# A change to a kernel

A Trainium2 kernel in raw Bass. Each change is traced through the code before it is run; then its result is given, and at the end why.

## The inputs

From the reference program:

~~~python
D_MODEL = 1024
BATCH = 1
SEQ = 256
DEPTH = 2
GRID_W = 64
CTX_LEN = 256
RET_HEADS = 4
RET_DK = 128
RET_DV = 256
RET_CHUNK = 128
RET_GAMMA_EXP0 = 5
NA_HEADS = 8
NA_DH = 64
NA_KH_MAX = 8
NA_KW = 16
FOU_GROUPS = 4
FOU_DG = 128
N_BRANCH = 3
D_FF = 2816
ROPE_BASE = 10000.0
LN_EPS = 1e-6
RET_QK_W = RET_HEADS * RET_DK
RET_V_W = RET_HEADS * RET_DV
NA_W = NA_HEADS * NA_DH
FOU_W = FOU_GROUPS * FOU_DG
SPLIT_SIZES = (RET_QK_W, RET_QK_W, RET_V_W, RET_V_W, NA_W, NA_W, NA_W, FOU_W, N_BRANCH * D_MODEL)
SPLIT_POINTS = tuple(sum(SPLIT_SIZES[:i + 1]) for i in range(len(SPLIT_SIZES) - 1))
D_IN = sum(SPLIT_SIZES)
DEEPNORM_ALPHA = (2 * DEPTH) ** 0.25
DEEPNORM_BETA = (8 * DEPTH) ** -0.25
kernel_name = 'hybrid_retention_natten_fnet_prefix_trunk'
~~~

The reference program's inputs, by name, type and shape:

~~~text
x: float32 [1, 256, 1024]
c: float32 [1, 1024]
ctx: float32 [1, 256, 1024]
c_ctx: float32 [1024]
ada_w: float32 [2, 1024, 9216]
ada_b: float32 [2, 9216]
ln_w: float32 [2, 3, 1024]
ln_b: float32 [2, 3, 1024]
ffa_w1: float32 [2, 1024, 2816]
ffa_w3: float32 [2, 1024, 2816]
ffa_w2: float32 [2, 2816, 1024]
mix_w_in: float32 [2, 1024, 8192]
ret_decay_logit: float32 [2, 2, 4]
ret_gn_w: float32 [2, 1024]
ret_gn_b: float32 [2, 1024]
ret_w_out: float32 [2, 1024, 1024]
na_rpb: float32 [2, 8, 15, 31]
na_w_out: float32 [2, 512, 1024]
fou_w_out: float32 [2, 512, 1024]
mix_w_o: float32 [2, 1024, 1024]
ffb_w1: float32 [2, 1024, 2816]
ffb_w3: float32 [2, 1024, 2816]
ffb_w2: float32 [2, 2816, 1024]
~~~

## The kernel

This version passes the check below. Parts that the changes do not touch are left out, as marked.

~~~python
from contextlib import ExitStack
import concourse.bass as bass
from concourse import mybir
F32 = mybir.dt.float32
F32R = mybir.dt.float32r
ALU = mybir.AluOpType
ACT = mybir.ActivationFunctionType
AXX = mybir.AxisListType.X
P = 128
D = 1024
KD = D // P
SEQ = CTX = 256
TOK = SEQ + CTX
NT = TOK // P
LT = SEQ // P
DEPTH = 2
FF = 2816
KF = FF // P
GRID_W = 64
ROWS = SEQ // GRID_W
RH, DK, DV = 4, 128, 256
NH, DH = 8, 64
FG = 4
RPB_R, RPB_C = 15, 31
TAB = 128
EPS = 1e-6
ALPHA = float((2 * DEPTH) ** 0.25)
# ... lines 28 to 33 stand in the diff
ADA_IT = 6
FFN_IT = KF // 2
SUBS = 3 * DEPTH
# ... lines 37 to 59 left out
def trunk(nc, io, out):
    AT = plan()
    END = AT["end"]
    ctx = ExitStack()
    with ctx:
        def sem(name):
            return ctx.enter_context(nc.semaphore(name))
        def sb(name, shape, dt=F32, scope=ctx):
            return scope.enter_context(nc.sbuf_tensor(name, shape, dt))
        ps = ctx.enter_context(nc.psum_tensor("ps", [P, 8, 512], F32))
        x = sb("x_res", [P, NT, D])
        raw = sb("raw", [P, RING, UN])
        wh = sb("wh", [P, RING, UN], F32R)
# ... lines 73 to 83 stand in the diff
        ropeC = sb("ropeC", [P, SEQ])
        ropeS = sb("ropeS", [P, SEQ])
        dft_d = sb("dft_d", [P, 2 * P])
# ... lines 87 to 93 stand in the diff
        lgt = sb("lgt", [P, DEPTH * 2 * RH])
        small = sb("small", [P, 8, DEPTH * 2 * RH])
        c2 = sb("c2", [P, 2, KD])
# ... lines 97 to 108 left out
        with Scope() as ffn:
            ffn.tag = "_f"
            g = sb("g", [P, KF, TOK], scope=ffn)
            T_ffn = transition(ffn)
            pad = T_ffn[3][0:NH * RPB_R, 0, 0:DEPTH * TAB].rearrange("p (l c) -> p l c", l=DEPTH)
        with Scope() as mix:
            rgz = sb("rgz", [P, KD, TOK], scope=mix)
            with Scope() as s:
                s.tag = "_m"
                T_mix = transition(s)
# ... lines 119 to 146 left out
        tab = nc.dram_tensor("rpb_table", [DEPTH, NH, RPB_R, TAB], F32).ap()
        loaded = [sem(f"loaded{i}") for i in range(RING)]
        w_rounded, w_split, unit_done = sem("w_rounded"), sem("w_split"), sem("unit_done")
# ... lines 150 to 158 stand in the diff
        stage_hi, stage_lo = sem("stage_hi"), sem("stage_lo")
        in_copied, rv_copied, nv_copied = sem("in_copied"), sem("rv_copied"), sem("nv_copied")
        rg_sig, rg_silu = sem("rg_sig"), sem("rg_silu")
        rope_mm, rope_done = sem("rope_mm"), sem("rope_done")
        dec_arg, dec_exp, dec_ready = sem("dec_arg"), sem("dec_exp"), sem("dec_ready")
        r_score, r_prob, r_out, r_copied, r_mean, r_cent, r_sq, r_var, r_vare, r_rstd, r_diag, r_spread, r_fin = [
            sem(n) for n in ("r_score", "r_prob", "r_out", "r_copied", "r_mean", "r_cent", "r_sq", "r_var", "r_vare", "r_rstd", "r_diag", "r_spread", "r_fin")]
        f_one, f_onec, f_two, f_hi, f_lo = [sem(n) for n in ("f_one", "f_onec", "f_two", "f_hi", "f_lo")]
        bias_in = [sem(f"bias_in{i}") for i in range(2)]
# ... lines 168 to 171 left out
        g_sig, g_sum = sem("g_sig"), sem("g_sum")
        dve_step, pool_step = sem("dve_step"), sem("pool_step")
        stored, slot_granted = sem("stored"), sem("slot_granted")
        def tiles(i):
            return NT if i < SUBS - 2 else LT
        def htiles(i):
            return NT if i < SUBS - 1 else LT
        def post0(i):
# ... lines 180 to 185 stand in the diff
            return TOK if l < DEPTH - 1 else SEQ
        ffns = [i for i in range(SUBS) if i % 3 != 1]
        def ff0(i):
# ... lines 189 to 195 left out
        f_items = [[(gr, s) for gr in range(FG) for s in range(2 if l < DEPTH - 1 else 1)] for l in range(DEPTH)]
        r0 = [0, len(r_items[0])]
# ... lines 198 to 203 stand in the diff
            return sum(streams(j) for j in range(i))
        def key_n(item):
            return TOK if item[1] == 0 else CTX
        def loop(eng, n):
            if n == 1:
                class One:
                    def __enter__(self):
                        return 0
                    def __exit__(self, *a):
                        return False
                return One()
            return eng.Fori(0, n)
        block = ctx.enter_context(nc.Block())
        @block.sync
        def _(sp):
# ... lines 219 to 232 left out
            sp.dma_start(c2[:, 0, :], io["c"].rearrange("a (k p) -> p (a k)", p=P), allow_slow_non_contiguous=True).then_inc(c_in, 16)
            sp.dma_start(c2[:, 1, :], io["c_ctx"].rearrange("(k p) -> p k", p=P), allow_slow_non_contiguous=True).then_inc(c_in, 16)
            for j in range(ADA_U):
                unit(j, rows(io["ada_w"][0], 0, 512, 2 * j, 2 * j + 2))
# ... lines 237 to 243 stand in the diff
            for dst, name in ((flip, "k_flip"), (swap, "k_swap"), (ropeC, "k_rope_c"), (ropeS, "k_rope_s"),
                              (dft_d, "k_dft_d"), (dft_n, "k_dft_n"), (wmask, "k_wmask")):
                sp.dma_start(dst[:], io[name]).then_inc(const_in, 16)
            for l in range(DEPTH):
                sp.dma_start(gnw[:, l, :], io["ret_gn_w"][l].rearrange("(k p) -> p k", p=P), allow_slow_non_contiguous=True).then_inc(const_in, 16)
                sp.dma_start(gnb[:, l, :], io["ret_gn_b"][l].rearrange("(k p) -> p k", p=P), allow_slow_non_contiguous=True).then_inc(const_in, 16)
# ... lines 250 to 258 left out
            def ffn(i):
# ... lines 260 to 263 left out
                if i + 1 < SUBS:
                    with loop(sp, ADA_IT) as k:
                        ada = io["ada_w"][(i + 1) // 3]
# ... lines 267 to 327 left out
        def _(act):
            A = nc.scalar
            def rounded(u0, i=0, step=0):
                if u0 >= END:
                    return
                s = u0 % RING
                act.wait_ge(loaded[s], i * (16 * step // RING) + 16 * (u0 // RING + 1))
                if u0 >= RING:
# ... lines 336 to 346 stand in the diff
                                 bias=mv[:, 1, t, 3:4]).then_inc(pre_norm, 1)
                def modulate(t):
                    act.wait_ge(h_turned, pre0(i) + t + 1)
                    y = ps[:, 2 * t:2 * t + 2].rearrange("p a n -> p (a n)").rearrange("p (k n) -> p k n", k=KD)
                    s = t // LT
                    for k in range(KD):
                        ins = A.activation(tB[:, t, k * P:(k + 1) * P], y[:, k], ACT.Identity, scale=modT[:, 1, k, s:s + 1],
                                           bias=modT[:, 0, k, s:s + 1])
                    ins.then_inc(h_mod, 1)
                def round_h(t):
# ... lines 357 to 393 stand in the diff
                def sig(v, mt, k, step, j):
                    act.wait_ge(unit_done, k * step + (v + 1))
                    act.wait_ge(ff_mul, k * 2 + (mt + 1))
                    A.activation(T_ffn[3][:, j, 0:N], ps[:, 2 * j, 0:N], ACT.Sigmoid).then_inc(ff_sig, 1)
# ... lines 398 to 416 left out
            def load_bias(l, h):
                if h >= 2:
                    act.wait_ge(n_max, n0[l] + len(n_items[l]) // NH * (h - 1))
                for r in range(ROWS):
                    row = (l * NH + h) * RPB_R + 7 - r
                    src = bass.AP(tab.tensor, offset=row * TAB, ap=[[1, GRID_W], [TAB, ROWS], [1, GRID_W]])
# ... lines 423 to 538 left out
            A.activation(c2s[:], c2[:], ACT.Sigmoid).then_inc(c_sig, 1)
            act.wait_ge(c_silu, 1)
            act.wait_ge(tables_set, 1)
            for s in range(2):
# ... lines 543 to 554 stand in the diff
            act.wait_ge(tab_in, 16 * DEPTH)
            act.wait_ge(const_in, 16 * N_CONST)
            A.activation(small[:, 0], lgt[:], ACT.Abs).then_inc(lg_abs, 1)
            act.wait_ge(lg_abs, 1)
# ... lines 559 to 570 stand in the diff
            steps = [0]
            def link(ins):
                steps[0] += 1
                ins.then_inc(pool_step, 1)
                pool.wait_ge(pool_step, steps[0])
            def rstd(which, t, done):
                m = mv[:, which, t]
                link(G.tensor_scalar(m[:, 1:2], m[:, 1:2], EPS, None, ALU.add))
                ins = G.tensor_tensor(m[:, 2:3], m[:, 1:2], nhalf[:, 0:1], ALU.pow)
# ... lines 580 to 585 left out
            def norm(i, post, pre):
                npost, npre = tiles(i - 1) if post else 0, htiles(i) if pre else 0
                for t in range(max(npost, npre) + 1):
                    if t < npost:
                        pool.wait_ge(post_stat, post0(i - 1) + t + 1)
                        rstd(0, t, post_rstd)
                    if 1 <= t <= npre:
                        pool.wait_ge(pre_stat, pre0(i) + t)
                        rstd(1, t - 1, pre_rstd)
# ... lines 595 to 612 left out
        def _(dve):
            V = nc.vector
            steps = [0]
            def link(ins):
                steps[0] += 1
                ins.then_inc(dve_step, 1)
                dve.wait_ge(dve_step, steps[0])
            def f(ap):
                return ap.bitcast(F32)
            def split(u0, i=0, step=0):
                if u0 >= END:
                    return
                dve.wait_ge(w_rounded, i * step + (u0 + 1))
                s = u0 % RING
                V.tensor_tensor(wl[:, s, :], raw[:, s, :], f(wh[:, s, :]), ALU.subtract).then_inc(w_split, 1)
            def ada_add(s, gi, u_last, k=0, ustep=0):
                dve.wait_ge(mod_bias, 32 * (s + 1))
# ... lines 630 to 650 stand in the diff
                    dve.wait_ge(ln_in, 32 * i)
                def stats(src, which, t, done):
                    for k in range(2):
                        ins = V.bn_stats(st[:, which, t, 6 * k:6 * k + 6], src[:, k * 512:(k + 1) * 512])
                    link(ins)
# ... lines 656 to 662 stand in the diff
                def affine(t):
                    a = tA[:, t % 2]
                    dve.wait_ge(post_rstd, post0(i - 1) + t + 1)
                    link(V.scalar_tensor_tensor(out=a, in0=a, scalar=mv[:, 0, t, 0:1], in1=lnw[:], op0=ALU.subtract, op1=ALU.mult))
                    V.scalar_tensor_tensor(out=x[:, t], in0=a, scalar=mv[:, 0, t, 2:3], in1=lnb[:], op0=ALU.mult,
                                           op1=ALU.add).then_inc(x_ready, 1)
                    dve.wait_ge(x_ready, post0(i - 1) + t + 1)
                def rest(t):
# ... lines 671 to 713 stand in the diff
                def mul(v, mt, row, k, step, j):
                    sgb = T_ffn[3][:, j, 0:N]
                    split(v + 4, k, step)
                    dve.wait_ge(ff_sig, k * 2 + (mt + 1))
                    V.tensor_tensor(sgb, sgb, ps[:, 2 * j, 0:N], ALU.mult).then_inc(ff_gate, 1)
# ... lines 719 to 723 left out
                if i + 1 < SUBS:
                    with loop(dve, ADA_IT) as k:
                        for j in range(2):
                            mul(u + 4 * j, m + j, j, k, 8, j)
                            split(u + 4 * j + 6, k, 8)
                            split(u + 4 * j + 7, k, 8)
# ... lines 730 to 736 stand in the diff
                form_b(i, AT["w2", i], g, KF)
            def rope(l):
# ... lines 739 to 744 left out
            def retention(l):
# ... lines 746 to 768 left out
                def centre(t):
                    dve.wait_ge(r_mean, b + t + 1)
                    for a in range(2):
                        ins = V.tensor_tensor(ro[:, t % 2, a], ro[:, t % 2, a], ps[:, 6, 0:SEQ], ALU.subtract)
# ... lines 773 to 781 left out
                def finish(t):
# ... lines 783 to 786 left out
                    for a in range(2):
                        ins = V.tensor_tensor(o[:, a], o[:, a], ps[:, 7, 0:SEQ], ALU.mult)
# ... lines 789 to 840 left out
            def mixer(l):
# ... lines 842 to 844 left out
                for k0, n, w in ((0, 2, N), (2, 1, TOK), (3, 1, N)):
                    with loop(dve, n) as k:
                        for j in range(4):
                            row = 4 * k0 + j
                            dst = rgz[:, bass.ds(k * 4 + row, 1), 0:w] if n > 1 else kq[:, row - KD, 0:w]
# ... lines 850 to 902 left out
                with loop(dve, 2) as k:
                    for mm in range(4):
# ... lines 905 to 915 left out
                        for n, (w, bank) in enumerate(((1, 3), (2, 4))):
# ... lines 917 to 919 left out
                            dve.wait_ge(g_sum, k * 20 + (q + 2 + 2 * n))
                            V.tensor_tensor(z, z, sg[:, w, 0:N], ALU.add).then_inc(g_sum, 1)
                            dve.wait_ge(g_sum, k * 20 + (q + 3 + 2 * n))
                form_b(i, AT["wo", l], rgz, KD)
            dve.sem_inc(ff_mul, 2)
# ... lines 925 to 931 stand in the diff
                dve.wait_ge(c_hi, s + 1)
# ... lines 933 to 945 stand in the diff
            link(V.tensor_tensor(small[:, 2], small[:, 1], small[:, 3], ALU.mult))
            link(V.tensor_tensor(small[:, 3], small[:, 2], small[:, 2], ALU.mult))
            link(V.tensor_scalar(small[:, 4], small[:, 3], 1.0 / 15, None, ALU.mult))
# ... lines 949 to 964 left out
        def _(pe):
            T = nc.tensor
            def three(out, a, b, start, stop):
                T.matmul(out, a[0], b[0], start=start, stop=False)
                T.matmul(out, a[0], b[1], start=False, stop=False)
# ... lines 970 to 983 stand in the diff
                s = u % RING
                ready(u, k, step)
                if j == 0:
                    pe.wait_ge(ada_sum, (k if step else 0) + (group + 1))
                for a in range(2):
                    kt = 2 * j + a
# ... lines 990 to 1038 stand in the diff
                def pair(v, mt, j, k, step):
                    pe.wait_ge(ff_mul, k * 2 + (mt + 1))
                    form_a(v, 2 * j, src, N, k, step)
# ... lines 1042 to 1060 stand in the diff
                kt_per = UN // width_
                for k in range(n):
                    s = (u + k) % RING
                    ready(u + k)
                    for kk in range(kt_per):
                        kt = k * kt_per + kk
# ... lines 1067 to 1073 left out
            def retention(l):
# ... lines 1075 to 1084 left out
                def values(t):
# ... lines 1086 to 1089 left out
                    kts = list(range(NT) if s == 0 else range(LT, NT))
# ... lines 1091 to 1129 left out
            def attention(l):
# ... lines 1131 to 1148 left out
                def values(t):
# ... lines 1150 to 1155 left out
                    kts = list(range(NT) if s == 0 else range(LT, NT))
# ... lines 1157 to 1165 left out
                    if t >= 2:
                        values(t - 2)
            def mixer(l):
# ... lines 1169 to 1182 stand in the diff
                    pe.wait_ge(in_copied, c0 + 3 + 8 + k + 1)
                    if k >= 2:
                        pe.wait_ge(rope_done, 8 * l + k - 1)
                    T.matmul(ps[:, 5 + k % 2, 0:SEQ], swap[:], kq[:, k, 0:SEQ], start=True, stop=True).then_inc(rope_mm, 1)
                pe.wait_ge(in_copied, c0 + 3 + 16)
                pe.wait_ge(ada_sum, 1 + G0 + 4)
# ... lines 1189 to 1229 left out
                with loop(pe, 2) as k:
                    for mm in range(4):
# ... lines 1232 to 1238 left out
                        pe.wait_ge(g_sum, k * 20 + (smn + 4))
                        form_a(v + 3, 3, (ah, al), N, k, 20, kts=4, last=False)
                        form_a(v + 3, 4, (fh, fl), N, k, 20, kts=4, row=4)
# ... lines 1242 to 1269 stand in the diff
    k = {"k_ident": np.eye(P, dtype=f32)}
    flip = np.zeros((P, P), f32)
# ... lines 1272 to 1298 left out
    cq = GRID_W - 1 - np.arange(P) % GRID_W
    start = np.clip(cq - 8, 0, GRID_W - 16)
# ... lines 1301 to 1308 stand in the diff
                                                 qry + CTX - key, SEQ - qry + key], 1).astype(f32))
    return k
# ... lines 1311 to 1313 left out
def kernel(**inputs):
# ... lines 1315 to 1318 left out
    arrays, io = {}, {}
    both = [("na_fou_w_out", np.concatenate([inputs["na_w_out"], inputs["fou_w_out"]], axis=1))]
    for name, a in [(n, inputs[n]) for n in _INS] + both + list(constants().items()):
        a = np.ascontiguousarray(a)
        arrays[f"in_{name}"] = a
        io[name] = nc.dram_tensor(f"in_{name}", a.shape, mybir.dt.from_np(a.dtype), kind="ExternalInput").ap()
# ... lines 1325 to 1328 left out
~~~

## The check

Each version is built for the chip and then run in the instruction-level simulator with its race detector on. The run must end, and the outputs must be finite and agree with the reference within bounds. A version can fail by a data race, a semaphore race, a deadlock, NaN or inf, wrong values, a read of memory that it has not written, or a refusal by the build. The simulator fills memory that was never written with NaN and refuses most reads of bytes that still belong to an earlier tile. The race detector takes semaphore waits and drains, with what follows from them, as order. Queue order serves between TensorE's matmuls and transposes, except in the row-tile case below; on another engine it does not order a compute instruction's write after an earlier compute instruction's read, whatever the distance. It also counts as data races, when nothing orders them, two engines on one PSUM bank and 32-partition quadrant, reads included; two matmuls from different row tiles of one tiling mode into one bank and quadrant; and two Pool instructions in which different Q7 cores both read or both write the same 16 partitions, the cores being counted from each operand's start partition. A wait on an engine's compute instruction covers its earlier compute instructions. Most reads of SBUF or PSUM bytes last written under another tensor's name are refused, padding included.

## Change 1, to the kernel above

~~~diff
--- before.py
+++ after.py
@@ -28,6 +28,7 @@
 C_RQ, C_RK, C_RV, C_RG = 0, 512, 1024, 2048
 C_NQ, C_NK, C_NV, C_FU, C_GT = 3072, 3584, 4096, 4608, 5120
 RING = 4
+TAIL = RING
 UN = 1024
 ADA_G = 6
 ADA_U = 4
@@ -73,11 +74,12 @@
         wl = sb("wl", [P, RING, UN], F32R)
         hh = sb("hh", [P, KD, TOK], F32R)
         hl = sb("hl", [P, KD, TOK], F32R)
-        sh_ = sb("stage_h", [P, 2, TOK], F32R)
-        sl_ = sb("stage_l", [P, 2, TOK], F32R)
+        sh_ = sb("stage_h", [P, TAIL, TOK], F32R)
+        sl_ = sb("stage_l", [P, TAIL, TOK], F32R)
         cs = sb("cs", [P, KD, 4], F32R)
         mod4 = sb("mod4", [36, 3 * D])
         modT = sb("modT", [P, 2, KD, 2])
+        modL = sb("modL", [P, 2, KD, 2])
         ident = sb("ident", [P, P])
         flip = sb("flip", [P, P])
         swap = sb("swap", [P, P])
@@ -87,7 +89,6 @@
         dft_n = sb("dft_n", [P, 2, 2, SEQ])
         wmask = sb("wmask", [P, GRID_W])
         mean256 = sb("mean256", [P, P])
-        sel = sb("sel", [4, 2])
         selb = sb("selb", [36, 2, P])
         gnw = sb("gnw", [P, DEPTH, KD])
         gnb = sb("gnb", [P, DEPTH, KD])
@@ -150,9 +151,9 @@
         c_in, ident_in, const_in, pad_zero, pad_in, tab_in, dist_in = [sem(n) for n in ("c_in", "ident_in", "const_in", "pad_zero", "pad_in", "tab_in", "dist_in")]
         x_in, tables_set, c_sig, c_silu, c_hi, c_lo = [sem(n) for n in ("x_in", "tables_set", "c_sig", "c_silu", "c_hi", "c_lo")]
         lg_abs, lg_exp, lg_ready = sem("lg_abs"), sem("lg_exp"), sem("lg_ready")
-        mod_zero, mod_bias, ada_sum = sem("mod_zero"), sem("mod_bias"), sem("ada_sum")
+        mod_taken, mod_bias, ada_sum = sem("mod_taken"), sem("mod_bias"), sem("ada_sum")
         gate_mm, gate_ready, mods_mm, mods_ready = [sem(n) for n in ("gate_mm", "gate_ready", "mods_mm", "mods_ready")]
-        ln_in, post_stat, post_rstd, x_ready = [sem(n) for n in ("ln_in", "post_stat", "post_rstd", "x_ready")]
+        y_tile, ln_in, post_stat, post_rstd, x_ready = [sem(n) for n in ("y_tile", "ln_in", "post_stat", "post_rstd", "x_ready")]
         pre_stat, pre_rstd, pre_norm, h_turned, h_mod, h_hi, h_lo = [
             sem(n) for n in ("pre_stat", "pre_rstd", "pre_norm", "h_turned", "h_mod", "h_hi", "h_lo")]
         ff_sig, ff_gate, ff_mul = sem("ff_sig"), sem("ff_gate"), sem("ff_mul")
@@ -180,6 +181,8 @@
             return sum(tiles(j) for j in range(i))
         def pre0(i):
             return sum(htiles(j) for j in range(i))
+        def y0(i):
+            return sum(tiles(j) - 1 for j in range(i))
         def width(i):
             return tiles(i) * P
         def mid(l):
@@ -198,6 +201,8 @@
         n0 = [0, len(n_items[0])]
         f0 = [0, len(f_items[0])]
         N_CONST = 12
+        def mod_bank(i):
+            return 3 if i else 7
         def streams(i):
             return 2 if tiles(i) == NT else 1
         def gate0(i):
@@ -237,7 +242,7 @@
             for t in range(LT):
                 sp.dma_start(x[:, t, :], io["x"][0, t * P:(t + 1) * P, :]).then_inc(x_in, 16)
                 sp.dma_start(x[:, LT + t, :], io["ctx"][0, t * P:(t + 1) * P, :]).then_inc(x_in, 16)
-            for dst, name in ((ident[:], "k_ident"), (sel[:], "k_sel"), (selb[32:36], "k_selb")):
+            for dst, name in ((ident[:], "k_ident"), (selb[32:36], "k_selb")):
                 sp.dma_start(dst, io[name]).then_inc(ident_in, 16)
             with loop(sp, ADA_G - 1) as i:
                 ada_group([ADA_U + j for j in range(ADA_U)], 0, i + 1, i, ADA_U)
@@ -336,11 +341,13 @@
                     act.wait_ge(unit_done, i * step + (u0 - RING + 1))
                 A.activation(wh[:, s, :], raw[:, s, :], ACT.Copy).then_inc(w_rounded, 1)
             def load_mod_bias(s):
-                act.wait_ge(mod_zero, s + 1)
-                for r in (0, 2):
-                    c0 = (s % 3) * 3 * D
-                    act.dma_start(mod4[r:r + 1, :], io["ada_b"][s // 3:s // 3 + 1, c0:c0 + 3 * D]).then_inc(mod_bias, 16)
-            def norm(i, tB, rounds=None):
+                if s >= 1:
+                    act.wait_ge(mod_taken, s)
+                c0 = (s % 3) * 3 * D
+                for row in range(4):
+                    src = io["ada_b"][s // 3:s // 3 + 1, c0:c0 + 3 * D] if row % 2 == 0 else io["k_zero"]
+                    act.dma_start(mod4[row:row + 1, :], src).then_inc(mod_bias, 16)
+            def norm(i, tB, u):
                 def pre_scale(t):
                     act.wait_ge(pre_rstd, pre0(i) + t + 1)
                     A.activation(tB[:, t], x[:, t], ACT.Identity, scale=mv[:, 1, t, 2:3],
@@ -357,37 +364,49 @@
                     act.wait_ge(h_mod, pre0(i) + t + 1)
                     A.activation(hh[:, :, t * P:(t + 1) * P], tB[:, t].rearrange("p (k n) -> p k n", k=KD),
                                  ACT.Copy).then_inc(h_hi, 1)
+                n = htiles(i)
                 if i == 0:
-                    for t in range(htiles(i)):
+                    for t in range(n):
                         pre_scale(t)
-                    rounds()
+                    with loop(act, ADA_G) as k:
+                        for j in range(ADA_U):
+                            rounded(RING + j, k, ADA_U)
+                else:
+                    for t in range(LT):
+                        pre_scale(t)
+                        for j in range(2):
+                            rounded(u + 2 * t + j)
                 act.wait_ge(mods_ready, i + 1)
-                for t in range(htiles(i) + 1):
-                    if 0 < i and t < htiles(i):
+                for t in range(LT):
+                    modulate(t)
+                    round_h(t)
+                if i > 0:
+                    for t in range(LT, n):
                         pre_scale(t)
-                    if t >= 1:
-                        modulate(t - 1)
-                        round_h(t - 1)
+                for t in range(LT, n):
+                    if t < NT - 1:
+                        modulate(t)
+                    round_h(t)
+                if i + 1 < SUBS:
+                    load_mod_bias(i + 1)
             def form_b(i, u, src, n, ready, base, per):
                 N = width(i)
                 def stage(k0, k=0, looped=False):
                     act.wait_ge(ready, k * (4 * per) + (base + per * (k0 + 1)))
-                    act.wait_ge(unit_done, k * 4 + (u + k0 - 1))
-                    A.activation(sh_[:, k0 % 2, 0:N], src[:, bass.ds(k * 4 + k0, 1), 0:N] if looped else src[:, k0, 0:N],
+                    if k0 >= TAIL:
+                        act.wait_ge(unit_done, k * 4 + (u + k0 - TAIL + 1))
+                    A.activation(sh_[:, k0 % TAIL, 0:N], src[:, bass.ds(k * 4 + k0, 1), 0:N] if looped else src[:, k0, 0:N],
                                  ACT.Copy).then_inc(stage_hi, 1)
-                stage(0)
-                stage(1)
-                if i + 2 < SUBS:
-                    load_mod_bias(i + 2)
-                steps = min((n - 2) // 4, (END - RING - u) // 4)
+                for k0 in range(TAIL):
+                    stage(k0)
+                steps = (n - TAIL) // 4
                 with loop(act, steps) as k:
                     for j in range(4):
-                        rounded(u + 4 + j, k, 4)
-                        stage(2 + j, k, steps > 1)
-                for k0 in range(steps * 4, n):
-                    rounded(u + 4 + k0)
-                    if k0 + 2 < n:
-                        stage(k0 + 2)
+                        rounded(u + RING + j, k, 4)
+                        stage(TAIL + j, k, steps > 1)
+                for k0 in range(steps * 4, n - TAIL):
+                    rounded(u + RING + k0)
+                    stage(TAIL + k0)
             def ffn(i):
                 N = htiles(i) * P
                 u, m = AT["w13", i], ff0(i)
@@ -543,12 +562,7 @@
                 A.activation(cs[:, :, 2 * s], c2[:, s, :], ACT.Copy).then_inc(c_hi, 1)
             for u in range(RING):
                 rounded(u)
-            def first_rounds():
-                with loop(act, ADA_G) as i:
-                    for j in range(ADA_U):
-                        rounded(RING + j, i, ADA_U)
-                load_mod_bias(1)
-            norm(0, T_ffn[4], first_rounds)
+            norm(0, T_ffn[4], RING)
             act.wait_ge(pad_in, 16 * DEPTH)
             for l in range(DEPTH):
                 act.dma_start(tab[l].rearrange("h r c -> (h r) c"), pad[:, l, :]).then_inc(tab_in, 16)
@@ -559,12 +573,12 @@
             A.activation(small[:, 1], small[:, 0], ACT.Exp, scale=-1.0).then_inc(lg_exp, 1)
             for l in range(DEPTH):
                 ffn(3 * l)
-                norm(3 * l + 1, T_ffn[4])
+                norm(3 * l + 1, T_ffn[4], AT["ret_in", l])
                 mixer(l)
-                norm(3 * l + 2, T_mix[4])
+                norm(3 * l + 2, T_mix[4], AT["w13", 3 * l + 2])
                 ffn(3 * l + 2)
                 if 3 * l + 3 < SUBS:
-                    norm(3 * l + 3, T_ffn[4])
+                    norm(3 * l + 3, T_ffn[4], AT["w13", 3 * l + 3])
         @block.gpsimd
         def _(pool):
             G = nc.gpsimd
@@ -630,21 +644,22 @@
                 dve.wait_ge(unit_done, k * ustep + (u_last + 1))
                 cols = mod4[0:4, bass.ds(k * 512 + gi * 512, 512)] if ustep else mod4[0:4, gi * 512:(gi + 1) * 512]
                 V.tensor_tensor(cols, cols, ps[0:4, 4, :], ALU.add).then_inc(ada_sum, 1)
-            def prepare(i, scale):
-                if i >= 0:
-                    T = T_mix if i % 3 == 1 else T_ffn
-                    for s in range(streams(i)):
-                        dve.wait_ge(gate_mm, gate0(i) + s + 1)
-                        V.tensor_scalar(T[2][:, s], ps[:, 5:7].rearrange("p a n -> p (a n)"), scale, None, ALU.mult)\
-                         .then_inc(gate_ready, 1)
-                if i + 1 < SUBS:
-                    dve.wait_ge(mods_mm, i + 2)
-                    V.tensor_copy(modT[:, 0], ps[:, 7, 0:2 * KD].rearrange("p (k s) -> p k s", s=2))
-                    V.tensor_scalar(modT[:, 1], ps[:, 7, 2 * KD:4 * KD].rearrange("p (k s) -> p k s", s=2), 1.0, None,
-                                    ALU.add).then_inc(mods_ready, 1)
-                    link(V.tensor_copy(mod4[32:36, 0:D], mod4[0:4, 2 * D:3 * D]))
-                    V.memset(mod4[0:4], 0.0).then_inc(mod_zero, 1)
-            def norm(i, T, post, pre, y_done, modulations=None):
+            def gates(i, scale):
+                T = T_mix if i % 3 == 1 else T_ffn
+                for s in range(streams(i)):
+                    dve.wait_ge(gate_mm, gate0(i) + s + 1)
+                    V.tensor_scalar(T[2][:, s], ps[:, 6 - 2 * s:8 - 2 * s].rearrange("p a n -> p (a n)"), scale, None, ALU.mult)\
+                     .then_inc(gate_ready, 1)
+            def modulations(i):
+                dve.wait_ge(mods_mm, i + 1)
+                y = ps[:, mod_bank(i), 0:8 * KD].rearrange("p (w k s h) -> p w k s h", w=2, k=KD, s=2)
+                V.tensor_copy(modT[:], y[:, :, :, :, 0])
+                link(V.tensor_copy(modL[:], y[:, :, :, :, 1]))
+                link(V.tensor_tensor(modT[:], modT[:], modL[:], ALU.add))
+                V.tensor_scalar(modT[:, 1], modT[:, 1], 1.0, None, ALU.add).then_inc(mods_ready, 1)
+            def take_gates(i):
+                V.tensor_copy(mod4[32:36, 0:D], mod4[0:4, 2 * D:3 * D]).then_inc(mod_taken, 1)
+            def norm(i, T, post, pre, y_done):
                 lnw, lnb, gateB, tA, tB = T
                 npost, npre = tiles(i - 1) if post else 0, htiles(i) if pre else 0
                 if post:
@@ -656,7 +671,10 @@
                     V.bn_aggr(mv[:, which, t, 0:2], st[:, which, t, 0:12]).then_inc(done, 1)
                 def residual(t):
                     a = tA[:, t % 2]
-                    dve.wait_ge(unit_done, y_done)
+                    if t < tiles(i - 1) - 1:
+                        dve.wait_ge(y_tile, y0(i - 1) + t + 1)
+                    else:
+                        dve.wait_ge(unit_done, y_done)
                     link(V.tensor_tensor(a, ps[:, 2 * t:2 * t + 2].rearrange("p a n -> p (a n)"), gateB[:, t // LT], ALU.mult))
                     link(V.scalar_tensor_tensor(out=a, in0=x[:, t], scalar=ALPHA, in1=a, op0=ALU.mult, op1=ALU.add))
                     stats(a, 0, t, post_stat)
@@ -671,43 +689,75 @@
                     dve.wait_ge(h_hi, pre0(i) + t + 1)
                     V.tensor_tensor(hl[:, :, t * P:(t + 1) * P], tB[:, t].rearrange("p (k n) -> p k n", k=KD),
                                     f(hh[:, :, t * P:(t + 1) * P]), ALU.subtract).then_inc(h_lo, 1)
+                def modulate(t):
+                    dve.wait_ge(h_turned, pre0(i) + t + 1)
+                    y = ps[:, 2 * t:2 * t + 2].rearrange("p a n -> p (a n)").rearrange("p (k n) -> p k n", k=KD)
+                    s = t // LT
+                    for k in range(KD):
+                        ins = V.tensor_scalar(tB[:, t, k * P:(k + 1) * P], y[:, k], modT[:, 1, k, s:s + 1],
+                                              modT[:, 0, k, s:s + 1], ALU.mult, ALU.add)
+                    ins.then_inc(h_mod, 1)
+                def front(t):
+                    if post:
+                        affine(t)
+                    if pre and t < npre:
+                        stats(x[:, t], 1, t, pre_stat)
                 if i == 0:
+                    dve.wait_ge(x_in, 16 * NT)
                     for t in range(npre):
-                        dve.wait_ge(x_in, 16 * NT)
-                        stats(x[:, t], 1, t, pre_stat)
-                    modulations()
-                    for t in range(npre):
+                        front(t)
+                    with loop(dve, ADA_G) as k:
+                        for j in range(ADA_U):
+                            split(RING + j, k, ADA_U)
+                        ada_add(0, 0, ADA_U - 1, k, ADA_U)
+                    modulations(0)
+                    for t in range(LT):
                         rest(t)
-                    return
-                for t in range(max(npost, npre) + 3):
-                    if t < npost:
-                        residual(t)
-                    if 1 <= t <= max(npost, npre):
-                        if post:
-                            affine(t - 1)
-                        if t <= npre:
-                            stats(x[:, t - 1], 1, t - 1, pre_stat)
-                    if 3 <= t <= npre + 2:
-                        rest(t - 3)
+                else:
+                    u = y_done
+                    residual(0)
+                    residual(1)
+                    front(0)
+                    if npost > LT:
+                        residual(2)
+                    front(1)
+                    if pre:
+                        modulations(i)
+                        split(u)
+                        split(u + 1)
+                    if npost > LT:
+                        residual(3)
+                    if pre:
+                        split(u + 2)
+                        split(u + 3)
+                        for t in range(LT):
+                            rest(t)
+                    for t in range(LT, npost):
+                        front(t)
+                if npre > LT:
+                    modulate(NT - 1)
+                    for t in range(LT, npre):
+                        rest(t)
+                if pre:
+                    take_gates(i)
             def form_b(i, u, src, n):
                 N, b = width(i), stage0(i)
                 def stage(k0, k=0, looped=False):
                     dve.wait_ge(stage_hi, k * 4 + (b + k0 + 1))
-                    V.tensor_tensor(sl_[:, k0 % 2, 0:N], src[:, bass.ds(k * 4 + k0, 1), 0:N] if looped else src[:, k0, 0:N],
-                                    f(sh_[:, k0 % 2, 0:N]), ALU.subtract).then_inc(stage_lo, 1)
-                stage(0)
-                stage(1)
-                if i % 3 == 1:
-                    prepare(i, 1.0)
-                steps_ = min((n - 2) // 4, (END - RING - u) // 4)
+                    V.tensor_tensor(sl_[:, k0 % TAIL, 0:N], src[:, bass.ds(k * 4 + k0, 1), 0:N] if looped else src[:, k0, 0:N],
+                                    f(sh_[:, k0 % TAIL, 0:N]), ALU.subtract).then_inc(stage_lo, 1)
+                for k0 in range(TAIL):
+                    stage(k0)
+                    if k0 == 0 and i % 3 == 1:
+                        gates(i, 1.0)
+                steps_ = (n - TAIL) // 4
                 with loop(dve, steps_) as k:
                     for j in range(4):
-                        split(u + 4 + j, k, 4)
-                        stage(2 + j, k, steps_ > 1)
-                for k0 in range(steps_ * 4, n):
-                    split(u + 4 + k0)
-                    if k0 + 2 < n:
-                        stage(k0 + 2)
+                        split(u + RING + j, k, 4)
+                        stage(TAIL + j, k, steps_ > 1)
+                for k0 in range(steps_ * 4, n - TAIL):
+                    split(u + RING + k0)
+                    stage(TAIL + k0)
             def ffn(i):
                 N = htiles(i) * P
                 u, m = AT["w13", i], ff0(i)
@@ -730,7 +780,7 @@
                         ada_add(i + 1, 0, u + 7, k, 8)
                     u += 8 * ADA_IT
                     it0 = ADA_IT
-                prepare(i, 0.5)
+                gates(i, 0.5)
                 with loop(dve, FFN_IT - it0) as k:
                     for j in range(2):
                         mul(u + 2 * j, m + 2 * it0 + j, 2 * it0 + j, k, 4, j)
@@ -925,7 +975,6 @@
             dve.sem_inc(in_copied, 4)
             dve.sem_inc(g_sum, 5)
             dve.sem_inc(ada_sum, 1)
-            V.memset(mod4[0:4], 0.0).then_inc(mod_zero, 1)
             dve.wait_ge(c_sig, 1)
             V.tensor_tensor(c2[:], c2[:], c2s[:], ALU.mult).then_inc(c_silu, 1)
             for s in range(2):
@@ -933,13 +982,7 @@
                 V.tensor_tensor(cs[:, :, 2 * s + 1], c2[:, s, :], f(cs[:, :, 2 * s]), ALU.subtract).then_inc(c_lo, 1)
             for u in range(RING):
                 split(u)
-            def first_modulations():
-                with loop(dve, ADA_G) as k:
-                    for j in range(ADA_U):
-                        split(RING + j, k, ADA_U)
-                    ada_add(0, 0, ADA_U - 1, k, ADA_U)
-                prepare(-1, 1.0)
-            norm(0, T_ffn, False, True, 0, first_modulations)
+            norm(0, T_ffn, False, True, 0)
             dve.wait_ge(lg_exp, 1)
             link(V.tensor_scalar(small[:, 2], small[:, 1], 2.0, None, ALU.add))
             link(V.reciprocal(small[:, 3], small[:, 2]))
@@ -970,14 +1013,14 @@
                 return T.matmul(out, a[1], b[0], start=False, stop=stop)
             def ready(u, k=0, step=0):
                 pe.wait_ge(w_split, k * step + (u + 1))
-            def form_a(u, bank, src, n, k=0, step=0, kts=KD, row=0, last=True):
+            def form_a(u, bank, src, n, k=0, step=0, kts=KD, row=0, last=True, n0=0):
                 s = u % RING
                 if row == 0:
                     ready(u, k, step)
                 for kt in range(kts):
                     c = (row + kt) * P
-                    ins = three(ps[:, bank, 0:n], (wh[:, s, c:c + P], wl[:, s, c:c + P]),
-                                (src[0][:, kt, 0:n], src[1][:, kt, 0:n]), kt == 0, kt == kts - 1)
+                    ins = three(ps[:, bank, n0:n], (wh[:, s, c:c + P], wl[:, s, c:c + P]),
+                                (src[0][:, kt, n0:n], src[1][:, kt, n0:n]), kt == 0, kt == kts - 1)
                 if last:
                     ins.then_inc(unit_done, 1)
             def ada(u, j, group, k=0, step=0):
@@ -990,49 +1033,85 @@
                     T.matmul(ps[0:4, 4, :], cs[:, kt, :], wh[:, s, a * 512:(a + 1) * 512], start=kt == 0, stop=False)
                     ins = T.matmul(ps[0:4, 4, :], cs[:, kt, :], wl[:, s, a * 512:(a + 1) * 512], start=False, stop=kt == KD - 1)
                 ins.then_inc(unit_done, 1)
-            def prepare(i):
-                if i >= 0:
-                    for s in range(streams(i)):
-                        if s:
-                            pe.wait_ge(gate_ready, gate0(i) + s)
-                        for a in range(2):
-                            ins = T.matmul(ps[:, 5 + a, :], selb[32:36, s, :], mod4[32:36, a * 512:(a + 1) * 512], start=True, stop=True)
-                        ins.then_inc(gate_mm, 1)
-                if i + 1 < SUBS:
-                    pe.wait_ge(ada_sum, 1 + ADA_G * (i + 2))
-                    for k in range(2 * KD):
-                        ins = T.matmul(ps[:, 7, 2 * k:2 * k + 2], mod4[0:4, k * P:(k + 1) * P], sel[:], start=True, stop=True)
-                    ins.then_inc(mods_mm, 1)
-            def turn(i, tB, some=None):
-                for t in some or range(htiles(i)):
-                    pe.wait_ge(pre_norm, pre0(i) + t + 1)
-                    for k in range(KD):
-                        ins = T.transpose(ps[:, 2 * t + k // 4, (k % 4) * P:(k % 4 + 1) * P], tB[:, t, k * P:(k + 1) * P], ident[:])
-                    ins.then_inc(h_turned, 1)
-                if not some or NT - 1 in some:
-                    pe.wait_ge(h_lo, pre0(i + 1))
+            def gates(i, s):
+                pe.wait_ge(mod_taken, i + 1)
+                for a in range(2):
+                    ins = T.matmul(ps[:, 6 - 2 * s + a, :], selb[32:36, s, :], mod4[32:36, a * 512:(a + 1) * 512],
+                                   start=True, stop=True)
+                ins.then_inc(gate_mm, 1)
+            def modulations(i):
+                pe.wait_ge(ada_sum, 1 + ADA_G * (i + 1))
+                if i:
+                    pe.wait_ge(post_stat, post0(i - 1) + 2)
+                for k in range(2 * KD):
+                    ins = T.transpose(ps[:, mod_bank(i), 4 * k:4 * k + 4], mod4[0:4, k * P:(k + 1) * P], ident[0:4, 0:4])
+                ins.then_inc(mods_mm, 1)
+            def turn(i, t):
+                tB = (T_mix if i % 3 == 2 else T_ffn)[4]
+                pe.wait_ge(pre_norm, pre0(i) + t + 1)
+                for k in range(KD):
+                    ins = T.transpose(ps[:, 2 * t + k // 4, (k % 4) * P:(k % 4 + 1) * P], tB[:, t, k * P:(k + 1) * P], ident[:])
+                ins.then_inc(h_turned, 1)
+            def begin(i, units):
+                if i:
+                    turn(i, 0)
+                    modulations(i)
+                    pe.wait_ge(mods_ready, i + 1)
+                    turn(i, 1)
+                pe.wait_ge(h_lo, pre0(i) + LT)
+                if htiles(i) == LT:
+                    for u, bank in units:
+                        form_a(u, bank, (hh, hl), SEQ)
+                    return
+                for u, bank in units:
+                    form_a(u, bank, (hh, hl), SEQ, last=False)
+                if i:
+                    turn(i, 2)
+                    turn(i, 3)
+                pe.wait_ge(h_lo, pre0(i + 1))
+                for u, bank in units:
+                    form_a(u, bank, (hh, hl), TOK, n0=SEQ)
             def form_b(i, u, n, made, count):
                 b = stage0(i)
-                def step(k0, k=0, first=False, last=False):
+                def product(k0, t, first=False, last=False):
                     s = (u + k0) % RING
+                    a = (sh_[:, k0 % TAIL, t * P:(t + 1) * P], sl_[:, k0 % TAIL, t * P:(t + 1) * P])
+                    for h in range(2):
+                        w = slice(h * 512, (h + 1) * 512)
+                        ins = three(ps[:, 2 * t + h, :], a, (wh[:, s, w], wl[:, s, w]), first, last)
+                    return ins
+                def staged(k0, k=0):
                     pe.wait_ge(w_split, k * 4 + (u + k0 + 1))
                     pe.wait_ge(stage_lo, k * 4 + (b + k0 + 1))
-                    for t in range(tiles(i))[::-1]:
-                        if first and t == LT - 1:
-                            pe.wait_ge(made, count)
-                        a = (sh_[:, k0 % 2, t * P:(t + 1) * P], sl_[:, k0 % 2, t * P:(t + 1) * P])
-                        for h in range(2):
-                            w = slice(h * 512, (h + 1) * 512)
-                            ins = three(ps[:, 2 * t + h, :], a, (wh[:, s, w], wl[:, s, w]), first, last)
+                def step(k0, k=0):
+                    staged(k0, k)
+                    for t in range(tiles(i)):
+                        ins = product(k0, t)
                     ins.then_inc(unit_done, 1)
-                head = (n - 1) % 4 or 4
-                for k0 in range(head):
-                    step(k0, first=k0 == 0)
-                if n - 1 - head > 0:
-                    with loop(pe, (n - 1 - head) // 4) as k:
+                staged(0)
+                late = (0, 1) if i % 3 != 1 else (2, 3)
+                for t in [t for t in range(tiles(i)) if t not in late] + [t for t in range(tiles(i)) if t in late]:
+                    if t == late[0]:
+                        pe.wait_ge(made, count)
+                    ins = product(0, t, first=True)
+                ins.then_inc(unit_done, 1)
+                body = n - TAIL - 1
+                for k0 in range(1, 1 + body % 4):
+                    step(k0)
+                head = 1 + body % 4
+                if body >= 4:
+                    with loop(pe, body // 4) as k:
                         for j in range(4):
                             step(head + j, k)
-                step(n - 1, last=True)
+                for t in range(tiles(i)):
+                    for k0 in range(n - TAIL, n):
+                        if t == 0:
+                            staged(k0)
+                        ins = product(k0, t, last=k0 == n - 1)
+                        if t == tiles(i) - 1:
+                            ins.then_inc(unit_done, 1)
+                        elif k0 == n - 1:
+                            ins.then_inc(y_tile, 1)
             def ffn(i):
                 N, u, m = htiles(i) * P, AT["w13", i], ff0(i)
                 src = (hh, hl)
@@ -1042,19 +1121,28 @@
                     form_a(v + 1, 2 * j + 1, src, N, k, step)
                 it0 = 0
                 if i + 1 < SUBS:
-                    with loop(pe, ADA_IT) as k:
+                    def modulated(k0, k=0, step=0, fresh=True):
+                        v = u + 8 * k0
                         for j in range(2):
-                            pair(u + 4 * j, m + j, j, k, 8)
+                            if j or fresh:
+                                pair(v + 4 * j, m + 2 * k0 + j, j, k, step)
                             for o in range(2):
-                                ada(u + 4 * j + 2 + o, 2 * j + o, ADA_G * (i + 1), k, 8)
+                                ada(v + 4 * j + 2 + o, 2 * j + o, ADA_G * (i + 1) + k0, k, step)
+                    begin(i, ((u, 0), (u + 1, 1)))
+                    modulated(0, fresh=False)
+                    with loop(pe, ADA_IT - 1) as k:
+                        modulated(1, k, 8)
                     u += 8 * ADA_IT
                     it0 = ADA_IT
-                prepare(i)
+                else:
+                    begin(i, ())
+                for s in range(streams(i)):
+                    if s:
+                        pe.wait_ge(ada_sum, 1 + ADA_G * (i + 2))
+                    gates(i, s)
                 with loop(pe, FFN_IT - it0) as k:
                     for j in range(2):
                         pair(u + 2 * j, m + 2 * it0 + j, j, k, 4)
-                if i + 1 < SUBS:
-                    pe.wait_ge(mods_ready, i + 2)
                 pe.wait_ge(gate_ready, gate0(i + 1))
                 form_b(i, AT["w2", i], KF, ff_mul, 2 + m + KF)
             def token_form(u, n, width_):
@@ -1169,14 +1257,20 @@
                 i, N, src = 3 * l + 1, mid(l), (hh, hl)
                 G0 = ADA_G * (i + 1)
                 c0 = IN_A * l + 1
-                def inputs(u, idx, n, gi, k=0, step=0):
+                def inputs(u, idx, n, gi, fresh=True):
                     for j in range(4):
-                        pe.wait_ge(in_copied, k * 4 + (c0 + idx + j))
-                        form_a(u + 2 * j, j, src, n, k, step)
-                        ada(u + 2 * j + 1, j, G0 + gi, k, step)
+                        if j or fresh:
+                            pe.wait_ge(in_copied, c0 + idx + j)
+                            form_a(u + 2 * j, j, src, n)
+                        ada(u + 2 * j + 1, j, G0 + gi)
                 u = AT["ret_in", l]
-                with loop(pe, 2) as k:
-                    inputs(u, 0, N, 0, k, 8)
+                if N == TOK:
+                    begin(i, ((u, 0),))
+                    inputs(u, 0, N, 0, fresh=False)
+                else:
+                    begin(i, ())
+                    inputs(u, 0, N, 0)
+                inputs(u + 8, 4, N, 1)
                 inputs(u + 16, 8, TOK, 2)
                 inputs(u + 24, 12, N, 3)
                 for k in range(8):
@@ -1242,28 +1336,25 @@
                         pe.wait_ge(g_sig, k * 12 + (sgn + 3))
                         form_a(v + 4, 5, src, N, k, 20)
                 pe.wait_ge(g_sum, 5 + 40 * (l + 1))
-                prepare(i)
-                pe.wait_ge(mods_ready, i + 2)
-                pe.wait_ge(gate_ready, gate0(i + 1))
-                form_b(i, AT["wo", l], KD, g_sum, 5 + 40 * (l + 1))
+                gates(i, 0)
+                if streams(i) > 1:
+                    gates(i, 1)
+                form_b(i, AT["wo", l], KD, gate_ready, gate0(i + 1))
             pe.wait_ge(c_lo, 2)
             with loop(pe, ADA_G) as k:
                 for j in range(ADA_U):
                     ada(j, j, 0, k, ADA_U)
-            pe.wait_ge(ident_in, 16 * 3)
-            turn(0, T_ffn[4], (0, 1))
-            prepare(-1)
+            pe.wait_ge(ident_in, 16 * 2)
+            turn(0, 0)
+            turn(0, 1)
+            modulations(0)
             pe.wait_ge(mods_ready, 1)
-            turn(0, T_ffn[4], (2, 3))
-            pe.wait_ge(tables_set, 1)
+            turn(0, 2)
+            turn(0, 3)
             for l in range(DEPTH):
                 ffn(3 * l)
-                turn(3 * l + 1, T_ffn[4])
                 mixer(l)
-                turn(3 * l + 2, T_mix[4])
                 ffn(3 * l + 2)
-                if 3 * l + 3 < SUBS:
-                    turn(3 * l + 3, T_ffn[4])
 def constants():
     import numpy as np
     f32 = np.float32
@@ -1301,8 +1392,9 @@
     ck = np.arange(GRID_W)
     inside = (ck[None] >= start[:, None]) & (ck[None] < start[:, None] + 16)
     k["k_wmask"] = np.where(inside, 0, -1e30).astype(f32)
-    k["k_sel"] = np.array([[1, 0], [1, 0], [0, 1], [0, 1]], f32)
-    k["k_selb"] = np.ascontiguousarray(np.broadcast_to(k["k_sel"][:, :, None], (4, 2, P)))
+    sel = np.array([[1, 0], [1, 0], [0, 1], [0, 1]], f32)
+    k["k_selb"] = np.ascontiguousarray(np.broadcast_to(sel[:, :, None], (4, 2, P)))
+    k["k_zero"] = np.zeros((1, 3 * D), f32)
     key = (np.arange(2)[None, :, None] * P + np.arange(P)[:, None, None]).astype(f32)
     qry = np.arange(SEQ, dtype=f32)[None, None, :]
     k["k_dist"] = np.ascontiguousarray(np.stack([np.maximum(qry - key, 0), np.maximum(key - qry, 0),
~~~

### Trace

1. Hunks in order.
- `TAIL = RING` is 4. `sh_` and `sl_` grow from 2 to 4 slots, `modL` is added and `sel` is dropped.
- Semaphores: `mod_zero` becomes `mod_taken`, and `y_tile` is new. `y0` and `mod_bank` (7 for i = 0, else 3) are new.
- Sync: the load of `sel` goes, so two DMAs raise `ident_in`.
- ACT: `load_mod_bias` issues four row DMAs instead of two. `norm` and `form_b` are reordered.
- DVE: `prepare` splits into `gates`, `modulations` and `take_gates`. `norm` gains `modulate` for the last tile. The memsets of `mod4` go.
- PE: `gates`, `modulations`, `turn` and `begin` replace the old functions. `form_a` takes `n0`, and the last four k-steps of `form_b` run tile by tile.
- Constants: `k_sel` goes, `k_zero` [1, 3072] comes.

2. Staging ring. ACT's `stage(k0)` for k0 >= 4 waits `unit_done >= u + k0 - 3`, which is the completion of step k0 - 4, the last reader of slot k0 % 4. For KF = 22, ACT stages 0..3, then `steps = (22 - 4) // 4` = 4 trips covering 4..19, then 20 and 21. PE has `body` = 17: step 0, step 1 (17 % 4 = 1), `head` = 2, four trips over 2..17, and the tail over 18..21. For KD = 8, ACT does one trip over 4..7. PE has body 3: steps 0..3 and the tail 4..7. Stage 7 needs step 3, which is outside the tail. Closed: the tail never waits for a slot that it holds itself.

3. `y_tile`. The tail increments it at k0 = n - 1 for every tile but the last, so three or one times per sublayer. `y0` sums `tiles(j) - 1`. `residual(t)` waits `y0(i-1) + t + 1` for those tiles, and the last tile waits `unit_done`. Tile t uses banks 2t and 2t + 1, so DVE reads other banks than those PE is still filling. Closed.

4. Gate banks. s = 0 uses 6 and 7, and s = 1 uses 4 and 5; the DVE slice `6 - 2 * s:8 - 2 * s` agrees. Does s = 1 overwrite the ada sums in bank 4? In `ffn`, PE first waits `ada_sum >= 1 + ADA_G * (i + 2)`, after DVE's last read. For tiles in `late`, `form_b` waits `gate_ready` (FFN, before the call) or `made` (mixer, before tiles 2 and 3). Banks 4..7 are then free. Closed for the printed accesses.

5. Modulation transposes. `T.transpose(ps[:, bank, 4k:4k+4], mod4[0:4, k*P:(k+1)*P], ident[0:4, 0:4])` turns [4, 128] into [128, 4] for 16 blocks, 64 columns, which is `8 * KD`. The column order is w, k, s, h, and rows 0..3 are stream 0 high, low, then stream 1 high, low. DVE copies h = 0 and h = 1 separately and adds them, so each add has no PSUM input. The linked copy completes before the add. For i > 0, bank 3 is written after `post_stat >= post0(i-1) + 2`, behind `residual(1)`, and `turn(i, 1)` follows `mods_ready`. Closed.

6. `mod4` reuse. `take_gates(i)` copies rows 0..3 to partitions 32..35 and increments `mod_taken`. DVE has waited `mods_mm >= i + 1` before it, so PE's transposes have read rows 0..3. ACT's `load_mod_bias(i + 1)` waits `mod_taken >= i + 1`. No earlier reader is overrun. The overwrite side is sound, which leaves the completion side.

7. How many increments does one load now give? The new body is `for row in range(4): ... act.dma_start(mod4[row:row + 1, :], src).then_inc(mod_bias, 16)`, so 4 x 16 = 64 per sublayer, where the old `for r in (0, 2)` gave 32. The consumer is in `ada_add`: `dve.wait_ge(mod_bias, 32 * (s + 1))`. Counting from `def _(dve)` at line 613 puts that line at 629, ahead of the hunk that starts at 630. No hunk edits it, so the factor 32 stays.

8. First trip, s = 0. The call of `load_mod_bias(0)` itself is in omitted lines; the function it calls is printed. Four DMAs are in flight on one semaphore and DVE waits for 32 of 64. The Trainium skill's DMA page says that each engine's share adds its own +1, that completion is not FIFO per issuing engine, and that DMAs in flight sharing a semaphore can fill one another's count. So 32 may come from any two rows, or from parts of all four. The wait can be met by different increments and does not show that rows 0..3 have landed. `ada_add` then reads and writes `mod4[0:4, gi * 512 ...]` with nothing printed that orders the other DMAs before it. ACT's later work is no substitute, since ACT does not wait for its own DMAs.

9. Next trip, s = 1. DVE waits 64. The four DMAs of load 0 alone reach 64, so the count alone does not show that any of load 1 has landed. Load 1 is issued at the end of ACT's `norm(0)`, while DVE's `ada_add(1, ...)` follows the `unit_done` of PE's first ada units. Those order the weights and bank 4, not the bias DMAs. At s = 5 the wait is 192 against the 384 that six loads give. The gap widens with s, and DVE may add into rows that a DMA then overwrites. Could another printed wait on `mod_bias` cover it? None appears.

10. Remaining places. `ident_in` now totals 32 and PE waits `16 * 2`, which agrees. `selb[32:36]` and `mod4[32:36]` both start at partition 32. `take_gates(i)` writes `mod4[32:36]` after DVE has passed sublayer i - 1's `gate_ready`, which followed PE's gate products, so the old gates have been read. In `norm`, ACT modulates every tile but tile 3, and DVE's `modulate(NT - 1)` takes tile 3; each has one `h_mod` increment. ACT's `round_h(3)` waits for all of them.

11. Forecast. The staging, bank and tile counts close. The fault is the mismatch of 64 produced and `32 * (s + 1)` awaited. It is met first at `ada_add` for sublayer 0, where four unordered DMA increments stand behind a half-count wait, so the semaphore race is expected at the wait itself. The data race on `mod4` rows 0..3 follows from it and ranks second. Wrong values would come after both.

Verdict before the run: it fails with a semaphore race (chance of passing: 4 in 100).

### Result

The version failed with a semaphore race.

~~~text
SemaphoreRace: DVE (I-4321) waits for semaphore $124 mod_bias >= 32, which can be met by Activation (I-1424) (incremented it to 16), Activation (I-1425) (incremented it to 32) and also by Activation (I-1426) (incremented it to 48), Activation (I-1427) (incremented it to 64): on hardware the wait may pass after either.
~~~

## Trying a fix

Steps 7 and 8 found this fault. DVE (I-4321) is the wait `mod_bias >= 32` in `ada_add`; Activation (I-1424) to (I-1427) are the four row DMAs, raising it to 64. The factor must be 64. A similar slip: `h_mod` now has two producers, so `round_h(2)` may count DVE's tile 3 instead.

~~~diff
--- before.py
+++ after.py
@@ -641,5 +641,5 @@
                 V.tensor_tensor(wl[:, s, :], raw[:, s, :], f(wh[:, s, :]), ALU.subtract).then_inc(w_split, 1)
             def ada_add(s, gi, u_last, k=0, ustep=0):
-                dve.wait_ge(mod_bias, 32 * (s + 1))
+                dve.wait_ge(mod_bias, 64 * (s + 1))
                 dve.wait_ge(unit_done, k * ustep + (u_last + 1))
                 cols = mod4[0:4, bass.ds(k * 512 + gi * 512, 512)] if ustep else mod4[0:4, gi * 512:(gi + 1) * 512]
@@ -692,4 +692,5 @@
                 def modulate(t):
                     dve.wait_ge(h_turned, pre0(i) + t + 1)
+                    dve.wait_ge(h_mod, pre0(i) + t)
                     y = ps[:, 2 * t:2 * t + 2].rearrange("p a n -> p (a n)").rearrange("p (k n) -> p k n", k=KD)
                     s = t // LT
~~~

Each load gives 64, and the next load follows `mod_taken`, so the new wait counts exactly the completed loads. The extra `h_mod` wait puts DVE's tile 3 increment after ACT's tile 2. It should not deadlock: ACT's tile 2 needs `front(2)`, `front(3)` and PE's turns, all ahead of it. The new risk is a second fault that the first one hid, in the rearranged norms, banks or left-out lines, since the run stopped at the first trip. Chance of passing: 70 in 100.

The patched version passed the check.

The run confirms that the patched version passes the whole check; it was not run on a chip. The factor 64 cures the reported race and gives up nothing. The second wait removes the `h_mod` ambiguity but adds more order than needed: all of DVE's tile 3 products now wait for ACT's tile 2, so that overlap is lost, though only their increment had to. No run tested either hunk alone.

## Why change 1 failed

The rule that decides the case: a wait for a count is sound only if the increments it needs are fixed. The check fails a wait that different increments can meet. The Trainium skill's DMA page supports it: completion is not FIFO per issuing engine, and DMAs sharing a semaphore can fill each other's count. Before the change, two DMAs per load matched the factor 32, so each wait asked for every increment issued so far. After the change each load gives 64 and the next load stays behind `mod_taken`, so in this wait only the factor is wrong: the increments beyond 32 are ordered neither after the wait nor after the increments that it counts.

A chip could be harmed too: by that page the wait can pass with rows still stale, and a late row could overwrite a sum already added. That harm was not run.

The trace in hindsight. The forecast was right. Steps 7 and 8 decided it; at s = 5, step 9's 192 against 384 is also correct.

Step 8's "ACT does not wait for its own DMAs" is false as written: ACT issues the `tab_in` DMAs and runs `act.wait_ge(tab_in, 16 * DEPTH)`. No printed line waits on `mod_bias` beyond the half count.

Step 10 closed `h_mod` after testing only `round_h(3)`. `round_h(2)` waits `pre0(i) + 3`, and after tiles 0 and 1 the third increment may be ACT's tile 2 or DVE's tile 3, which nothing printed in the failing version orders. The trace missed that second semaphore race. No run reported it; the patched version orders the two and passed.

Step 4 misplaces the FFN's wait: there `late` is (0, 1) and those tiles wait `ff_mul`, while the `gate_ready` wait before the call is what frees banks 4 to 7 for tiles 2 and 3. Its conclusion stands.

Step 8 left the call of `load_mod_bias(0)` to omitted lines; the message shows four increments by Activation.

To carry over. When a change alters how many DMAs raise one semaphore, recompute every wait on it from the increments that it needs: here, where each DMA adds 16, DMAs times 16. Where two engines raise one semaphore, test each intermediate wait as well as the final total.
